# A change to a kernel

A Trainium2 kernel in Tile for eight cores. Each change is traced through the code before it is run; then its result is given, and at the end why.

## The inputs

From the reference program:

~~~python
D_MODEL = 1024
BATCH = 1
SEQ = 512
DEPTH = 1
N_HEADS = 8
HEAD_DIM = 64
ATTN_WIDTH = N_HEADS * HEAD_DIM
MOBA_BLOCK = 256
MOBA_TOPK = 3
Q_BLOCK = 128
POOL_WINDOWS = (2, 4, 8, 16)
N_POOL_GROUPS = 4
POOL_WIDTH = D_MODEL // 2
POOL_GROUP = POOL_WIDTH // N_POOL_GROUPS
N_BUCKETS = 32
MAX_DISTANCE = 128
D_FF = 2816
CONV_WIDTH = 3
N_BRANCHES = 2
ALPHA = (2.0 * DEPTH) ** 0.25
BETA = (8.0 * DEPTH) ** -0.25
LN_EPS = 1e-5
IN_COLS = 3 * ATTN_WIDTH + POOL_WIDTH + N_BRANCHES * D_MODEL
NEG = -1e30
kernel_name = "hybrid_moba_pool_gated_deepnorm"
_drawn_inputs = setup_float32
def setup_float32(seed: int = 0) -> dict:
    key = jax.random.key(0)
    ks = jax.random.split(key, 20)
    f32 = jnp.float32
    nrm = lambda k, shape, s: jax.random.normal(k, shape, f32) * s
    x = jax.random.normal(ks[0], (BATCH, SEQ, D_MODEL), f32)
    w_in = nrm(ks[1], (DEPTH, D_MODEL, IN_COLS), D_MODEL ** -0.5)
    col_scale = jnp.ones((IN_COLS,), f32).at[2 * ATTN_WIDTH:3 * ATTN_WIDTH].set(BETA)
    w_in = w_in * col_scale
    rel_bias = nrm(ks[2], (N_HEADS, N_BUCKETS), 0.5)
    w_pool_group = nrm(ks[3], (DEPTH, N_POOL_GROUPS, POOL_GROUP, POOL_GROUP), POOL_GROUP ** -0.5)
    pool_scale = 1.0 + nrm(ks[4], (DEPTH, POOL_WIDTH), 0.02)
    w_branch_attn = nrm(ks[5], (DEPTH, ATTN_WIDTH, D_MODEL), ATTN_WIDTH ** -0.5 * BETA)
    w_branch_pool = nrm(ks[6], (DEPTH, POOL_WIDTH, D_MODEL), POOL_WIDTH ** -0.5 * BETA)
    w_out = nrm(ks[7], (DEPTH, D_MODEL, D_MODEL), D_MODEL ** -0.5 * BETA)
    ln1_g = 1.0 + nrm(ks[8], (DEPTH, D_MODEL), 0.02)
    ln1_b = nrm(ks[9], (DEPTH, D_MODEL), 0.02)
    w_ffn_in = nrm(ks[10], (DEPTH, D_MODEL, 2 * D_FF), D_MODEL ** -0.5)
    conv_w = nrm(ks[11], (DEPTH, CONV_WIDTH, D_FF), CONV_WIDTH ** -0.5)
    conv_b = nrm(ks[12], (DEPTH, D_FF), 0.01)
    w_ffn_out = nrm(ks[13], (DEPTH, D_FF, D_MODEL), D_FF ** -0.5 * BETA)
    ln2_g = 1.0 + nrm(ks[14], (DEPTH, D_MODEL), 0.02)
    ln2_b = nrm(ks[15], (DEPTH, D_MODEL), 0.02)
    return {"x": x, "w_in": w_in, "rel_bias": rel_bias, "w_pool_group": w_pool_group,
            "pool_scale": pool_scale, "w_branch_attn": w_branch_attn, "w_branch_pool": w_branch_pool,
            "w_out": w_out, "ln1_g": ln1_g, "ln1_b": ln1_b, "w_ffn_in": w_ffn_in,
            "conv_w": conv_w, "conv_b": conv_b, "w_ffn_out": w_ffn_out,
            "ln2_g": ln2_g, "ln2_b": ln2_b}
def setup_float32(seed=0):
    import zlib
    import numpy as np
    out = dict(_drawn_inputs(seed))
    spreads = {}
    factors = {'rel_bias': 8.0,
     'pool_scale': 25.232,
     'w_branch_attn': 3.195,
     'ln1_g': 2.857,
     'ln1_b': 2.706,
     'conv_b': 22.808,
     'ln2_g': 8.253,
     'ln2_b': 8.231}
    for name, (base, spread) in spreads.items():
        noise = np.random.default_rng([zlib.crc32(name.encode()), seed]).standard_normal(out[name].shape)
        drawn = base * np.exp(spread * noise) if base else spread * noise
        out[name] = __import__('jax').numpy.asarray(drawn.astype(out[name].dtype))
    for name, factor in factors.items():
        out[name] = (out[name] * factor).astype(out[name].dtype)
    return out
def setup_inputs():
    return {k: jnp.asarray(v).astype(jnp.bfloat16) for k, v in setup_float32(0).items()}
~~~

## The kernel

This version passes the check below.

~~~python
import math
import ml_dtypes
import numpy as np
import concourse.bass as bass
from concourse import mybir
from concourse.libnrt import PhysicalAddress, logical_to_physical_core_id
from concourse.replica_groups import get_dma_mask_from_physical
BF = mybir.dt.bfloat16
F32 = mybir.dt.float32
ACT = mybir.ActivationFunctionType
ALU = mybir.AluOpType
AX = mybir.AxisListType
bf16 = ml_dtypes.bfloat16
S, D, H, HD = 512, 1024, 8, 64
FF = 2816
FC = FF // 8
NB = FC // 16
ALPHA = 2.0 ** 0.25
EPS = 1e-5
NF = 639
RA = 1.0 / ALPHA
def input_shard_spec():
    chip = ("core_a", "core_b", "hbm")
    return {"rel_bias": (chip, None), "w_branch_attn": (None, None, chip),
            "w_out": (None, None, "hbm"), "w_ffn_out": (None, None, chip)}
def _bucket_table():
    n = np.arange(0, 512)
    nf = np.maximum(n, 1).astype(np.float32)
    large = 16 + (np.log(nf / np.float32(16)) / np.float32(math.log(8.0)) * np.float32(16)).astype(np.int32)
    large = np.minimum(large, 31)
    return np.where(n < 16, n, large)
def _consts():
    bk = _bucket_table()
    oh = np.zeros((33, NF), np.float32)
    for i in range(NF):
        d = 511 - i
        if d < 0:
            oh[32, i] = 1
        else:
            oh[bk[d], i] = 1
    band = np.zeros((8, 128, 304), np.float32)
    k = np.arange(128)[:, None]
    j = np.arange(144)[None, :]
    for c in range(8):
        w = (2, 4, 8, 16)[c // 2]
        m = ((j - k >= 0) & (j - k < w)).astype(np.float32)
        dg = (j == k).astype(np.float32)
        first = m / np.minimum(j + 1, w) - dg
        fhi = first.astype(bf16).astype(np.float32)
        band[c, :, 0:144] = m / w - dg
        band[c, :, 144:288] = fhi
        band[c, :, 288:304] = (first - fhi)[:, :16]
    return oh.astype(bf16), band.astype(bf16)
def kernel(tc, ins, outs):
    nc = tc.nc
    out = outs[0]
    oneh_np, band_np = _consts()
    c_oneh = nc.inline_tensor(oneh_np, name="c_oneh")
    c_band = nc.inline_tensor(band_np, name="c_band")
    x, w_in = ins["x"], ins["w_in"]
    PSUM = bass.MemoryType.PSUM
    with (
        nc.allow_non_contiguous_dma(reason="small loads"),
        tc.tile_pool(name="w", bufs=1) as wp,
        tc.tile_pool(name="ps", bufs=8, space=PSUM) as pp,
    ):
        ctr = [0]
        def T(shape, dt=BF, name=None):
            ctr[0] += 1
            nm = name or f"t{ctr[0]}"
            return wp.tile(list(shape), dt, name=nm, tag=nm)
        def PS(shape=(128, 512), dt=F32):
            ctr[0] += 1
            return pp.tile(list(shape), dt, name=f"ps{ctr[0]}", tag="ps")
        def after(load, ev):
            tc.add_manual_dep(load.ins, ev.ins.name,
                              mybir.DependencyInfo(mybir.DependencyClass.Sync, mybir.DependencyReason.DATA),
                              reason="keep the DMA queues free for the exchange")
        nt = (8, 8, 6)
        mm = nc.tensor.matmul
        pid = nc.sync.partition_id()
        pair, side = pid // 2, pid % 2
        vpid = nc.vector.partition_id()
        vpair = vpid // 2
        xs = [T([128, D], name=f"x{i}") for i in range(4)]
        eye_t = T([128, 128], name="eye")
        anti_t = T([128, 128], name="anti")
        oneh = T([33, NF], name="oneh")
        rb = T([33, 1], name="rb")
        frow = T([1, NF + 1], name="frow")
        hank = T([128, 512], name="hank")
        wq = T([128, 8, 4, 64], name="wq")
        wg = T([128, 2, 8, 128], name="wg")
        band = T([128, 304], name="band")
        xo = T([128, 2, 256], name="xo")
        wpg = T([128, 4, 128], name="wpg")
        psc4 = T([4, 128], name="psc4")
        wbp = T([128, 4, 128], name="wbp")
        wba = T([128, 4, 128], name="wba")
        wo = T([128, 8, 512], name="wo")
        lnt = [T([128, 2, (256, 128)[i]], name=f"lnt{i}") for i in range(2)]
        cw4 = T([4, FC], name="cw4")
        wfi = T([128, 2, 8, FC], name="wfi")
        wfo = T([128, NB, 128], name="wfo")
        r_a = [T([128, 4, 256], name=f"r_a{i}") for i in range(2)]
        r_p = [T([128, 4, 256], name=f"r_p{i}") for i in range(2)]
        r_m = [T([128, 8, 64], name=f"r_m{i}") for i in range(2)]
        r_hh = [T([128, 2, 8, 2, 64], name=f"r_h{i}") for i in range(2)]
        r_h = [r_hh[k // 2][:, k % 2, :, :, :] for k in range(4)]
        r_g = [[T([128, n, 256], name=f"r_g{a}{i}") for i, n in enumerate(nt)] for a in range(2)]
        r_st = [T([128, 8, n, 6], F32, name=f"r_st{i}") for i, n in enumerate((2, 2, 1, 1, 1, 1))]
        r_fin = [T([128, 8, 128], name=f"r_fin{i}") for i in range(4)]
        shared = [*r_a, *r_p, *r_m, *r_hh, *r_g[0], *r_g[1], *r_st, *r_fin]
        eye, anti = eye_t[:], anti_t[:]
        with (
            tc.collective(replica_groups=[list(range(8))], shared_outs=[t[:] for t in shared], sems=20) as cc,
            tc.manual_schedule(),
        ):
            s_ap, s_m = [[cc.sems[0]] * 2, [cc.sems[1]] * 2], cc.sems[2:4]
            s_st, s_fin, s_h = cc.sems[4:10], cc.sems[10:14], cc.sems[14:17]
            s_g = [[cc.sems[17]] * 3, [cc.sems[18], *[cc.sems[19]] * 2]]
            wt = T([128, 256], name="wt")
            nc.vector.memset(wt[:], 0.0)
            nc.vector.memset(eye, 0.0)
            nc.vector.memset(anti, 0.0)
            nc.gpsimd.affine_select(out=eye, in_=eye, compare_op=ALU.not_equal, fill=1.0, base=0, pattern=[[-1, 128]], channel_multiplier=1)
            nc.gpsimd.affine_select(out=anti, in_=anti, compare_op=ALU.not_equal, fill=1.0, base=-127, pattern=[[1, 128]], channel_multiplier=1)
            eps = T([128, 1], F32, name="eps")
            nc.gpsimd.memset(eps[:], EPS * RA * RA)
            nc.vector.memset(rb[:], -1e30)
            nc.vector.memset(frow[:, NF:], 0.0)
            pidx = T([1, 4], F32, name="pidx")
            nc.vector.memset(pidx[:, bass.ds(vpair, 1)], 0.0)
            nc.scalar.dma_start(out=xs[1][:], in_=x[0, 128:256, :])
            nc.scalar.dma_start(out=rb[0:32, :], in_=ins["rel_bias"][0, :].unsqueeze(1))
            nc.scalar.dma_start(out=oneh[:], in_=c_oneh[:, :])
            nc.scalar.preload_act_table(ACT.Exp)
            chain = []
            def paced(ld):
                chain.append(ld)
                if len(chain) > depth[0]:
                    after(ld, chain[-1 - depth[0]])
                return ld
            depth = [4]
            def ldx(i):
                nc.sync.dma_start(out=xs[i][:], in_=x[0, i * 128:(i + 1) * 128, :])
            def ldq(t):
                nc.sync.dma_start(
                    out=wq[:, :, t, :],
                    in_=w_in[0, :, bass.ds(pid * 64 + t * 512, 64)].rearrange("(c p) n -> p c n", p=128))
            def ldg(t):
                nc.sync.dma_start(
                    out=wg[:, t, :, :],
                    in_=w_in[0, :, bass.ds(pid * 128 + 2048 + t * 1024, 128)].rearrange("(c p) n -> p c n", p=128))
            def ldo(c):
                paced(nc.sync.dma_start(
                    out=wo[:, 2 * c:2 * c + 2, :],
                    in_=ins["w_out"][0, c * 256:(c + 1) * 256, :].rearrange("(c p) n -> p c n", p=128)))
            def ldi(c2, s):
                paced(nc.sync.dma_start(
                    out=wfi[:, s, c2 * 2:(c2 + 1) * 2, :],
                    in_=ins["w_ffn_in"][0, c2 * 256:(c2 + 1) * 256, bass.ds(pid * FC + s * FF, FC)].rearrange("(c p) n -> p c n", p=128)))
            def ldln(i):
                nme = ("ln1_g", "ln1_b", "ln2_g", "ln2_b")[i]
                if i < 2:
                    src = ins[nme][0, bass.ds(side * 512, 512)].rearrange("(q n) -> q n", q=2).unsqueeze(1).to_broadcast([2, 64, 256])
                else:
                    src = ins[nme][0, bass.ds(pid * 128, 128)].unsqueeze(0).to_broadcast([128, 128])
                nc.sync.dma_start(out=lnt[i // 2][:, i % 2, :], in_=src)
            wfo_r = ins["w_ffn_out"][0].rearrange("(R f) n -> R f n", R=8)
            def ldwfo(t):
                src = wfo_r[:, 128 * t:128 * t + 16 * nt[t], :].rearrange("R (a b) n -> R a b n", a=16)
                paced(nc.sync.dma_start(out=wfo[:, 8 * t:8 * t + nt[t], :], in_=src.rearrange("R a b n -> R a (b n)")))
            warm_ps = PS()
            def warm(n):
                for _ in range(n):
                    mm(warm_ps[:, 0:256], wt[:, 0:128], wt[:], start=True, stop=True)
            xT = [T([128, 8, 128], name=f"xT{i}") for i in range(4)]
            qT = T([128, S], name="qT")
            kT = T([128, S], name="kT")
            nc.gpsimd.memset(qT[64:128, :], 0.0)
            nc.gpsimd.memset(kT[64:128, :], 0.0)
            def xtr(i):
                for c0, c1, cp in ((0, 5, nc.vector.tensor_copy), (5, 8, nc.scalar.copy)):
                    ps = PS([128, c1 - c0, 128], BF)
                    for c in range(c0, c1):
                        nc.tensor.transpose(ps[:, c - c0, :], xs[i][:, c * 128:(c + 1) * 128], eye)
                    cp(xT[i][:, c0:c1, :], ps[:])
            def qk(i):
                sl = slice(i * 128, (i + 1) * 128)
                ps = PS([128, 128])
                for c in range(8):
                    mm(ps[:], wq[:, c, 0:2, :], xT[i][:, c, :], start=(c == 0), stop=(c == 7))
                nc.scalar.mul(qT[0:64, sl], ps[0:64, :], 0.125)
                nc.scalar.copy(kT[0:64, sl], ps[64:128, :])
            ldx(0)
            ldq(0)
            ldq(1)
            ldx(2)
            warm(11)
            xtr(0)
            xtr(1)
            ldx(3)
            ldq(2)
            ldq(3)
            for i, n, cp in ((0, 320, nc.vector.tensor_copy), (320, NF - 320, nc.scalar.copy)):
                ps = PS()
                mm(ps[0:1, 0:n], rb[:], oneh[:, i:i + n], start=True, stop=True)
                cp(frow[:, i:i + n], ps[0:1, 0:n])
            f1 = frow[:, 0:512]
            hv = [list(q) for q in f1.ap]
            nc.sync.dma_start(out=hank[:], in_=bass.AP(tensor=f1.tensor, offset=f1.offset, ap=[hv[0], [1, 128], [1, 512]]))
            ldg(0)
            nc.sync.dma_start(out=band[:], in_=c_band[bass.ds(pid, 1), :, :].rearrange("o p f -> (o p) f"))
            nc.sync.dma_start(out=psc4[:], in_=ins["pool_scale"][0, :].rearrange("(g d) -> g d", g=4))
            nc.sync.dma_start(out=cw4[0:3, :], in_=ins["conv_w"][0, :, bass.ds(pid * FC, FC)])
            ldg(1)
            nc.sync.dma_start(out=cw4[3:4, :], in_=ins["conv_b"][:, bass.ds(pid * FC, FC)])
            ldln(0)
            ldln(1)
            nc.sync.dma_start(out=wpg[:], in_=ins["w_pool_group"][0].rearrange("g c d -> (g c) d").rearrange("(p b) d -> p b d", b=4))
            nc.sync.dma_start(out=wbp[:], in_=ins["w_branch_pool"][0, :, bass.ds(pid * 128, 128)].rearrange("(g p) n -> p g n", p=128))
            nc.sync.dma_start(out=wba[:], in_=ins["w_branch_attn"][0].rearrange("(p b) n -> p b n", b=4))
            ev = {}
            sps, pt_ps, o_ps, d_ps, vp_ps, g_ps = {}, {}, {}, {}, {}, {}
            nm = T([128, 4], F32, name="nm")
            P = {i: T([128, 128 * (i + 1)], name=f"P{i}") for i in range(4)}
            den = T([128, 4], F32, name="den")
            rinv = T([128, 4], F32, name="rinv")
            diag = T([128, 4, 128], name="diag")
            PT = {i: T([128, i + 1, 128], name=f"PT{i}") for i in range(4)}
            vpn = [T([128, 2, 128], name=f"vpn{a}") for a in range(2)]
            v1 = [t[:, :, 0:64] for t in vpn]
            pn = [t[:, :, 64:128] for t in vpn]
            tg = {(br, a): T([128, 256], name=f"tg{br}{a}") for br in range(2) for a in range(2)}
            dT = [T([128, 256], name=f"dT{a}") for a in range(2)]
            aT = [T([64, 256], name=f"aT{a}") for a in range(2)]
            m0, m1 = ([T([128, 256], name=f"{nme}{a}") for a in range(2)] for nme in ("m0", "m1"))
            mx = [T([128, 8, 64], name=f"mx{a}") for a in range(2)]
            def twice(ap):
                return ap.rearrange("p (P s) -> p P s", P=4).unsqueeze(2).to_broadcast([ap.shape[0], 4, 2, 64])
            def vp(i):
                a = i // 2
                if a not in vp_ps:
                    vp_ps[a] = PS([128, 2, 128])
                for c in range(8):
                    mm(vp_ps[a][:, i % 2, :], xT[i][:, c, :], wq[:, c, 2:4, :], start=(c == 0), stop=(c == 7))
            def vp_out(a):
                (nc.vector.tensor_copy, nc.scalar.copy)[a](vpn[a][:], vp_ps[a][:])
            def score_qk(i):
                n = 128 * (i + 1)
                ps = sps[i] = PS()
                mm(ps[:, 0:n], qT[:, i * 128:(i + 1) * 128], kT[:, 0:n], start=True, stop=False)
            def score_bias(i):
                n = 128 * (i + 1)
                mm(sps[i][:, 0:n], anti, hank[:, 384 - 128 * i:512], start=False, stop=True)
            def score(i):
                score_qk(i)
                score_bias(i)
            def smax(i):
                smax_m(i)
                smax_e(i)
            def smax_m(i):
                n = 128 * (i + 1)
                nc.vector.tensor_reduce(nm[:, i:i + 1], sps[i][:, 0:n], axis=AX.X, op=ALU.max, negate=True)
            def smax_e(i):
                n = 128 * (i + 1)
                nc.scalar.activation(P[i][:], sps[i][:, 0:n], ACT.Exp, bias=nm[:, i:i + 1], accum_out=den[:, i:i + 1])
            def sdiag(i):
                nc.vector.reciprocal(rinv[:, i:i + 1], den[:, i:i + 1])
                nc.vector.tensor_scalar(diag[:, i, :], eye, rinv[:, i:i + 1], 0.5 * RA, op0=ALU.mult, op1=ALU.mult)
            def ptr(i):
                pt_ps[i] = [PS([128, min(4, i + 1), 128])] if i < 3 else [PS([128, 2, 128]), PS([128, 2, 128])]
                for k in range(i + 1):
                    ps = pt_ps[i][0][:, k, :] if i < 3 else pt_ps[i][k // 2][:, k % 2, :]
                    mm(ps, P[i][:, k * 128:(k + 1) * 128], diag[:, i, :], start=True, stop=True)
            def pv(i, ks):
                a = i // 2
                if a not in o_ps:
                    o_ps[a] = PS([128, 256])
                for k in ks:
                    mm(o_ps[a][0:64, (i % 2) * 128:(i % 2 + 1) * 128], v1[k // 2][:, k % 2, :], PT[i][:, k, :],
                       start=(k == 0), stop=(k == i), tile_position=(0, 0), skip_group_check=True)
            def gate(br, a, c0=0, c1=8):
                if c0 == 0:
                    g_ps[br, a] = PS([128, 256])
                for c in range(c0, c1):
                    for i in range(2):
                        mm(g_ps[br, a][:, i * 128:(i + 1) * 128], wg[:, br, c, :], xT[2 * a + i][:, c, :],
                           start=(c == 0 and i == 0), stop=(c == 7 and i == 1), skip_group_check=True)
                if c1 == 8:
                    nc.scalar.activation(tg[br, a][:], g_ps[br, a][:], ACT.Tanh, scale=0.5)
            def send_a(a):
                ev["a", a] = (nc.vector.tensor_copy, nc.scalar.copy)[a](aT[a][:], o_ps[a][0:64, :])
                cc.remote_dma_broadcast_einops(r_a[a][:], aT[a][:], remote_sem=s_ap[a][0],
                                               repeat="R (a b) s -> S (R a) b s", sizes=dict(b=4))
            def diff_pv(a):
                i = 2 * a + 1
                d_ps[a] = ps = PS([128, 256])
                def d(lw, rw, c0, **kw):
                    mm(ps[64:128, c0:c0 + rw.shape[1]], lw, rw, tile_position=(0, 64), skip_group_check=True, **kw)
                if a == 0:
                    d(pn[0][:, 0, :], band[:, 144:288], 0, start=True, stop=False)
                    pv(i, (0,))
                    d(pn[0][:, 0, :], band[:, 288:304], 0, start=False, stop=False)
                else:
                    d(pn[1][:, 0, :], band[:, 0:144], 0, start=True, stop=False)
                    pv(i, (0,))
                    d(pn[0][:, 1, :], band[:, 128:144], 0, start=False, stop=False)
                d(pn[a][:, 1, :], band[:, 0:128], 128, start=False, stop=True)
                pv(i, range(1, i + 1))
                ev["d", a] = nc.scalar.copy(dT[a][64:128, :], ps[64:128, :])
                cc.remote_dma_broadcast_einops(r_p[a][:], dT[a][64:128, :], remote_sem=s_ap[a][1],
                                               repeat="R (a b) s -> S (R a) b s", sizes=dict(b=4))
            def branch_pool(a):
                if a == 1:
                    cc.wait_inc(s_ap[1][0], 32, acquire=[r_p[1][:], r_a[1][:]])
                yp = PS([128, 256])
                for b in range(4):
                    mm(yp[:], wc[:, b, :], r_p[a][:, b, :], start=(b == 0), stop=(b == 3))
                nc.vector.scalar_tensor_tensor(m1[a][:], tg[1, a][:], 1.0, yp[:], op0=ALU.add, op1=ALU.mult)
            def branch_mm(a):
                ya = PS([128, 256])
                for b in range(4):
                    mm(ya[:], wba[:, b, :], r_a[a][:, b, :], start=(b == 0), stop=(b == 3))
                return ya
            def branch_att(a, ya):
                nc.vector.scalar_tensor_tensor(m0[a][:], tg[0, a][:], 1.0, ya[:], op0=ALU.add, op1=ALU.mult)
            def branch_mix(a):
                ev["m", a] = nc.vector.tensor_tensor(mx[a][:].rearrange("p (P d) s -> p P d s", d=2), twice(m0[a][:]), twice(m1[a][:]), op=ALU.add)
                cc.remote_dma_broadcast_einops(r_m[a][:], mx[a][:], remote_sem=s_m[a], rearrange="R p S s -> S p R s")
            qk(0)
            qk(1)
            xtr(2)
            score_qk(0)
            xtr(3)
            qk(2)
            score_qk(1)
            qk(3)
            vp(0)
            score_bias(1)
            smax(1)
            score_bias(0)
            smax(0)
            score(3)
            sdiag(1)
            sdiag(0)
            vp(1)
            vp_out(0)
            gate(0, 0, 0, 4)
            ptr(1)
            nc.vector.tensor_copy(PT[1][:], pt_ps[1][0][:])
            score(2)
            ptr(0)
            gate(0, 0, 4, 6)
            nc.vector.tensor_copy(PT[0][:], pt_ps[0][0][:])
            diff_pv(0)
            pv(0, (0,))
            send_a(0)
            ldo(0)
            after(chain[-1], ev["a", 0])
            ldln(2)
            ldo(1)
            ldln(3)
            for q in range(2):
                nc.sync.dma_start(out=xo[q * 64:(q + 1) * 64, :, :],
                                  in_=x[0].rearrange("(a t) n -> t a n", a=2)[bass.ds(pair * 64, 64), :, bass.ds(side * 512 + q * 256, 256)])
            ldo(2)
            ldo(3)
            smax_m(3)
            gate(0, 0, 6, 8)
            gate(1, 0, 0, 3)
            sc_ps = PS([128, 4, 4], BF)
            nc.tensor.transpose(sc_ps[:, 0, :], psc4[:], eye_t[0:4, 0:4])
            psc = T([128, 4], name="psc")
            nc.vector.tensor_copy(psc[:], sc_ps[:, 0, :])
            wt_ps = PS([128, 4, 128], BF)
            for b in range(4):
                nc.tensor.transpose(wt_ps[:, b, :], wpg[:, b, :], eye)
            wpT = T([128, 4, 128], name="wpT")
            nc.scalar.copy(wpT[:], wt_ps[:])
            smax_e(3)
            sw = T([128, 4, 128], name="sw")
            nc.vector.tensor_tensor(sw[:], wbp[:], psc[:].unsqueeze(2).to_broadcast([128, 4, 128]), op=ALU.mult)
            smax(2)
            gate(1, 0, 3, 8)
            vp(2)
            wc_ps = PS([128, 4, 128])
            for b in range(4):
                for g in range(4):
                    mm(wc_ps[32 * g:32 * g + 32, b, :], wpT[:, b, 32 * g:32 * g + 32], sw[:, g, :],
                       start=True, stop=True, tile_position=(0, 32 * g), skip_group_check=True)
            wc = T([128, 4, 128], name="wc")
            nc.vector.tensor_scalar(wc[:], wc_ps[:], 0.5 * RA, None, op0=ALU.mult)
            sdiag(3)
            sdiag(2)
            vp(3)
            vp_out(1)
            cc.wait_inc(s_ap[0][0], 32, acquire=[r_p[0][:], r_a[0][:]])
            ya = branch_mm(0)
            branch_att(0, ya)
            branch_pool(0)
            branch_mix(0)
            ptr(3)
            nc.scalar.copy(PT[3][:, 2:4, :], pt_ps[3][1][:])
            nc.scalar.copy(PT[3][:, 0:2, :], pt_ps[3][0][:])
            ptr(2)
            nc.vector.tensor_copy(PT[2][:], pt_ps[2][0][:])
            gate(0, 1)
            diff_pv(1)
            pv(2, range(3))
            send_a(1)
            gate(1, 1, 0, 4)
            def z_start(r, ws):
                z = PS([128, 256])
                for i, w in enumerate(ws):
                    mm(z[:], w, r, start=(i == 0), stop=False, skip_group_check=True)
                return z
            def z_add(z, lw, rw, last):
                for q in range(2):
                    mm(z[q * 64:(q + 1) * 64, :], lw, rw[:, q * 256:(q + 1) * 256],
                       start=False, stop=last, tile_position=(0, 64 * q), skip_group_check=True)
            class Norm:
                def __init__(self, z, ln, a):
                    self.z, self.ln, self.k = z, ln, 2 * ln + a
                    nme = f"l{ln}{a}"
                    self.m = T([128, 2], F32, name=nme + "m")
                    self.mu = self.m[:, 0:1]
                    self.st = T([128, 6], F32, name=nme + "st")
                    self.rs = T([128, 1], F32, name=nme + "rs")
                    self.t = T([128, 256], name=nme + "t")
                    self.o = T([128, 256], name=nme + "o")
                def stats(self):
                    ev["st", self.k] = nc.vector.bn_stats(self.st[:], self.z[:])
                def share(self):
                    r = r_st[self.k]
                    for dst, src in ((r[:, :, 0, :], self.st[:]), (r[64:128, :, 1, :], self.st[0:64, :]), (r[0:64, :, 1, :], self.st[64:128, :])):
                        cc.remote_dma_broadcast_einops(dst, src, remote_sem=s_st[self.k], repeat="R p s -> S p R s")
                def gather(self):
                    cc.wait_inc(s_st[self.k], 48, acquire=[r_st[self.k][:]])
                def mean(self):
                    r = r_st[self.k][:].rearrange("p (P h) w s -> p P (h w s)", h=2)[:, bass.ds(vpair, 1), :]
                    nc.vector.bn_aggr(self.m[:], r.rearrange("p o (g s) -> p (o g) s", s=6))
                    nc.scalar.activation(self.rs[:], self.m[:, 1:2], ACT.Abs_reciprocal_sqrt, bias=eps[:])
                def center(self):
                    nc.vector.scalar_tensor_tensor(self.t[:], self.z[:], self.mu, lnt[self.ln][:, 0, :], op0=ALU.subtract, op1=ALU.mult)
                def scale(self, i, n):
                    sl = slice(i * n, (i + 1) * n)
                    nc.vector.scalar_tensor_tensor(self.o[:, sl], self.t[:, sl], self.rs[:], lnt[self.ln][:, 1, sl], op0=ALU.mult, op1=ALU.add)
            class RowNorm:
                def __init__(self, zs, js, k):
                    self.zs, self.js, self.k, n = zs, js, k, len(js)
                    nme = f"r{k}"
                    self.m = T([128, n, 2], F32, name=nme + "m")
                    self.st = T([128, n, 6], F32, name=nme + "st")
                    self.rs = T([128, n], F32, name=nme + "rs")
                    self.t = T([128, n, 128], name=nme + "t")
                    for i, j in enumerate(js):
                        o2[j] = T([128, 128], name=f"o2{j}")
                def stats(self):
                    for i, z in enumerate(self.zs):
                        nc.vector.bn_stats(self.st[:, i, :], z)
                def share(self):
                    cc.remote_dma_broadcast_einops(r_st[self.k][:], self.st[:], remote_sem=s_st[self.k], repeat="R p n s -> S p R n s")
                def mean(self):
                    cc.wait_inc(s_st[self.k], 16, acquire=[r_st[self.k][:]])
                    for i in range(len(self.js)):
                        nc.vector.bn_aggr(self.m[:, i, :], r_st[self.k][:, :, i, :])
                    nc.scalar.activation(self.rs[:], self.m[:, :, 1], ACT.Abs_reciprocal_sqrt, bias=eps[:])
                def center(self):
                    for i, z in enumerate(self.zs):
                        nc.vector.scalar_tensor_tensor(self.t[:, i, :], z, self.m[:, i, 0:1], lnt[1][:, 0, :], op0=ALU.subtract, op1=ALU.mult)
                def scale(self):
                    for i, j in enumerate(self.js):
                        nc.vector.scalar_tensor_tensor(o2[j][:], self.t[:, i, :], self.rs[:, i:i + 1], lnt[1][:, 1, :], op0=ALU.mult, op1=ALU.add)
            o2 = {}
            hres = [T([128, 256], name=f"hres{a}") for a in range(2)]
            def residual(a):
                src = r_hh[a][:].rearrange("p i (P h) q s -> p i h q P s", h=2)
                src = src[:, bass.ds(vpid % 2, 1), bass.ds(vpid // 4, 1), bass.ds(vpid // 2 % 2, 1), :, :]
                nc.vector.tensor_copy(hres[a][:].rearrange("p (P s) -> p P s", P=4), src.rearrange("p i h q P s -> p (i h q P) s"))
            def z2_start(z, a, i):
                mm(z, hres[a][:, i * 128:(i + 1) * 128], eye, start=True, stop=False, skip_group_check=True)
            z1 = [z_start(xo[:, 0, :], [eye])]
            def project(a):
                cc.wait_inc(s_m[a], 16, acquire=[r_m[a][:]])
                for c in range(8):
                    z_add(z1[a], r_m[a][:, c, :], wo[:, c, :], c == 7)
            A = Norm(z1[0], 0, 0)
            def hsend(a, i):
                hps = PS([128, 128], BF)
                nc.tensor.transpose(hps[:], h1[a][:, i * 128:(i + 1) * 128], eye)
                hT = T([128, 2, 64], name=f"hT{a}{i}")
                ev["h", a, i] = (nc.scalar.copy, nc.vector.tensor_copy)[a](hT[:].rearrange("p q r -> p (q r)"), hps[:])
                k = a * 2 + i
                cc.remote_dma_broadcast_einops(r_h[k][:], hT[:], remote_sem=s_h[min(k, 2)], repeat="R p q s -> S p R q s")
            fps, cv, tail, ge, gT = {}, {}, {}, {}, {}
            def ffn_in(a, s, t, i):
                n = nt[t] * 16
                if (a, s, t) not in fps:
                    fps[a, s, t] = PS([128, 256])
                r = r_h[2 * a + i][:].rearrange("p (P h) q s -> p h q P s", h=2)
                for h in range(2):
                    for q in range(2):
                        mm(fps[a, s, t][0:n, :], wfi[:, s, 4 * h + 2 * q + i, 128 * t:128 * t + n], r[:, h, q, :, :],
                           start=(i == 0 and h == 0 and q == 0), stop=(i == 1 and h == 1 and q == 1))
            def conv(a, t):
                n = nt[t] * 16
                ps = fps[a, 0, t]
                c = cv[a, t] = T([128, 256], F32, name=f"cv{a}{t}")
                nc.scalar.activation(c[0:n, :], ps[0:n, :], ACT.Identity, bias=cw[0:n, t, 3:4], scale=cw[0:n, t, 2:3])
                if a == 0:
                    tail[t] = T([128, 2], F32, name=f"tail{t}")
                    nc.vector.tensor_copy(tail[t][0:n, :], ps[0:n, 254:256])
                def tap(k, d):
                    nc.vector.scalar_tensor_tensor(c[0:n, d:], ps[0:n, 0:256 - d], cw[0:n, t, k:k + 1], c[0:n, d:], op0=ALU.mult, op1=ALU.add)
                    if a == 1:
                        nc.vector.scalar_tensor_tensor(c[0:n, 0:d], tail[t][0:n, 2 - d:2], cw[0:n, t, k:k + 1], c[0:n, 0:d], op0=ALU.mult, op1=ALU.add)
                tap(1, 1)
                tap(0, 2)
            def gelu(a, t):
                n = nt[t] * 16
                ge[a, t] = T([128, 256], BF, name=f"ge{a}{t}")
                nc.scalar.activation(ge[a, t][0:n, :], cv[a, t][0:n, :], ACT.Gelu)
            def glu(a, t):
                n = nt[t] * 16
                g = gT[a, t] = T([n, 256], BF, name=f"gT{a}{t}")
                nc.vector.scalar_tensor_tensor(g[:], fps[a, 1, t][0:n, :], RA, ge[a, t][0:n, :], op0=ALU.mult, op1=ALU.mult)
                cc.remote_dma_broadcast_einops(r_g[a][t][:], g[:], remote_sem=s_g[a][t],
                                               repeat="R (a b) s -> S (R a) b s", sizes=dict(a=16))
            project(0)
            A.stats()
            A.share()
            gate(1, 1, 4, 8)
            gates = {(0, 0): ev["m", 0], (0, 1): ev["a", 1], (0, 3): ev["st", 0]}
            for s in range(2):
                for c2 in range(4):
                    if (s, c2) < (1, 2):
                        ldi(c2, s)
                        if (s, c2) in gates:
                            after(chain[-1], gates[s, c2])
            nc.scalar.preload_act_table(ACT.Abs_reciprocal_sqrt)
            nc.scalar.preload_act_table(ACT.Abs_reciprocal_sqrt)
            branch_pool(1)
            ya = branch_mm(1)
            A.gather()
            A.mean()
            branch_att(1, ya)
            A.center()
            z1.append(z_start(xo[:, 1, :], [eye]))
            B = Norm(z1[1], 0, 1)
            h1 = [A.o, B.o]
            cw_ps = PS([128, 3, 4], BF)
            cw = T([128, 3, 4], F32, name="cw")
            for t in range(3):
                nc.tensor.transpose(cw_ps[0:16 * nt[t], t, :], cw4[:, 128 * t:128 * t + 16 * nt[t]], eye_t[0:4, 0:4])
            branch_mix(1)
            warm(8)
            A.scale(0, 128)
            A.scale(1, 128)
            nc.vector.tensor_copy(cw[:, 0:2, :], cw_ps[:, 0:2, :])
            nc.vector.tensor_copy(cw[0:96, 2, :], cw_ps[0:96, 2, :])
            hsend(0, 0)
            hsend(0, 1)
            ldi(2, 1)
            after(chain[-1], ev["h", 0, 1])
            project(1)
            B.stats()
            for k in range(2):
                cc.wait_inc(s_h[k], 16, acquire=[r_h[k][:]])
            ffn_in(0, 0, 0, 0)
            B.share()
            ldi(3, 1)
            after(chain[-1], ev["st", 1])
            for t in range(3):
                ldwfo(t)
                after(chain[-1], ev["st", 1])
            ffn_in(0, 0, 1, 0)
            ffn_in(0, 0, 2, 0)
            ffn_in(0, 0, 0, 1)
            B.gather()
            B.mean()
            B.center()
            B.scale(0, 128)
            B.scale(1, 128)
            nc.scalar.preload_act_table(ACT.Gelu)
            ffn_in(0, 0, 1, 1)
            ffn_in(0, 0, 2, 1)
            hsend(1, 0)
            hsend(1, 1)
            ffn_in(0, 1, 0, 0)
            ffn_in(0, 1, 0, 1)
            cc.wait_inc(s_h[2], 32, acquire=[r_h[k][:] for k in range(2, 4)])
            for t in range(3):
                conv(0, t)
            gelu(0, 0)
            glu(0, 0)
            for t in range(1, 3):
                gelu(0, t)
                for i in range(2):
                    ffn_in(0, 1, t, i)
                glu(0, t)
            residual(0)
            for i in range(2):
                ffn_in(1, 0, 0, i)
            conv(1, 0)
            for i in range(2):
                ffn_in(1, 0, 1, i)
            conv(1, 1)
            gelu(1, 0)
            for i in range(2):
                ffn_in(1, 1, 0, i)
            glu(1, 0)
            for i in range(2):
                ffn_in(1, 0, 2, i)
            conv(1, 2)
            gelu(1, 1)
            for i in range(2):
                ffn_in(1, 1, 1, i)
            glu(1, 1)
            gelu(1, 2)
            nc.scalar.preload_act_table(ACT.Abs_reciprocal_sqrt)
            for i in range(2):
                ffn_in(1, 1, 2, i)
            glu(1, 2)
            residual(1)
            def ffn_out(z, a, i, t):
                if i == 0:
                    if a == 1 and t < 2:
                        cc.wait_inc(s_g[1][t], (16, 32)[t], acquire=[r[:] for r in (r_g[1][0:1], r_g[1][1:3])[t]])
                    elif t == 0:
                        cc.wait_inc(s_g[0][0], 48, acquire=[r[:] for r in r_g[0]])
                for b in range(nt[t]):
                    mm(z, r_g[a][t][:, b, i * 128:(i + 1) * 128], wfo[:, 8 * t + b, :],
                       start=False, stop=(t == 2 and b == nt[2] - 1), skip_group_check=True)
            def deliver(j):
                cc.remote_dma_broadcast_einops(r_fin[j][:], o2[j][:], remote_sem=s_fin[j], repeat="R p f -> S p R f")
                cc.wait_inc(s_fin[j], 16, acquire=[r_fin[j][:]])
                nc.sync.dma_start(out=out[0, 128 * j:128 * (j + 1), :], in_=r_fin[j][:].rearrange("p R f -> p (R f)"))
            def deliver_direct(js):
                for arm in tc.SwitchCoreId([mybir.EngineType.Pool, mybir.EngineType.SP]):
                    rank = arm.logical % 8
                    chip = arm.logical - rank
                    dst = logical_to_physical_core_id(chip)
                    pa = PhysicalAddress.from_phys(dst)
                    for j in js:
                        cc.remote_dma(r_fin[j][:, rank, :], o2[j][:],
                                      remote_sem=s_fin[j], pid=pa.pnc, routing_id=pa.rid,
                                      dma_engine_mask=get_dma_mask_from_physical(arm.pa.phys, dst))
                    if rank == 0:
                        inc = sum(bin(get_dma_mask_from_physical(logical_to_physical_core_id(chip + r), dst)).count("1") for r in range(8))
                        for j in js:
                            cc.wait_inc(s_fin[j], inc, acquire=[r_fin[j][:]])
                            nc.sync.dma_start(out=out[0, 128 * j:128 * (j + 1), :], in_=r_fin[j][:].rearrange("p R f -> p (R f)"))
            def finish(n):
                n.center()
                n.scale()
            N = []
            for j in range(4):
                z = PS([128, 128])[:]
                z2_start(z, j // 2, j % 2)
                for t in range(3):
                    ffn_out(z, j // 2, j % 2, t)
                if j == 2:
                    N[j - 1].mean()
                N.append(RowNorm([z], (j,), 2 + j))
                N[j].stats()
                N[j].share()
                if j in (1, 3):
                    N[j - 1].mean()
                if j > 0:
                    finish(N[j - 1])
                    if j < 3:
                        deliver(j - 1)
            N[3].mean()
            finish(N[3])
            deliver_direct((2, 3))
~~~

## The check

Each version is built for the chip and then run in the instruction-level simulator with its race detector on. The run must end, and the outputs must be finite and agree with the reference within bounds. A version can fail by a data race, a semaphore race, a deadlock, NaN or inf, wrong values, a read of memory that it has not written, or a refusal by the build. The simulator fills memory that was never written with NaN and refuses most reads of bytes that still belong to an earlier tile. Tile gives a tile its slot at its first write; tiles of one tag take their slots in the order in which the code first writes them, while other ready work may be reordered; a deadlock over slots is found when the kernel is built.

## Change 1, to the kernel above

~~~diff
--- before.py
+++ after.py
@@ -214,12 +214,10 @@
             nc.sync.dma_start(out=band[:], in_=c_band[bass.ds(pid, 1), :, :].rearrange("o p f -> (o p) f"))
             nc.sync.dma_start(out=psc4[:], in_=ins["pool_scale"][0, :].rearrange("(g d) -> g d", g=4))
             nc.sync.dma_start(out=cw4[0:3, :], in_=ins["conv_w"][0, :, bass.ds(pid * FC, FC)])
+            nc.sync.dma_start(out=wpg[:], in_=ins["w_pool_group"][0].rearrange("g c d -> (g c) d").rearrange("(p b) d -> p b d", b=4))
+            nc.sync.dma_start(out=wbp[:], in_=ins["w_branch_pool"][0, :, bass.ds(pid * 128, 128)].rearrange("(g p) n -> p g n", p=128))
             ldg(1)
             nc.sync.dma_start(out=cw4[3:4, :], in_=ins["conv_b"][:, bass.ds(pid * FC, FC)])
-            ldln(0)
-            ldln(1)
-            nc.sync.dma_start(out=wpg[:], in_=ins["w_pool_group"][0].rearrange("g c d -> (g c) d").rearrange("(p b) d -> p b d", b=4))
-            nc.sync.dma_start(out=wbp[:], in_=ins["w_branch_pool"][0, :, bass.ds(pid * 128, 128)].rearrange("(g p) n -> p g n", p=128))
             nc.sync.dma_start(out=wba[:], in_=ins["w_branch_attn"][0].rearrange("(p b) n -> p b n", b=4))
             ev = {}
             sps, pt_ps, o_ps, d_ps, vp_ps, g_ps = {}, {}, {}, {}, {}, {}
@@ -357,19 +355,15 @@
             diff_pv(0)
             pv(0, (0,))
             send_a(0)
-            ldo(0)
-            after(chain[-1], ev["a", 0])
-            ldln(2)
-            ldo(1)
-            ldln(3)
             for q in range(2):
-                nc.sync.dma_start(out=xo[q * 64:(q + 1) * 64, :, :],
-                                  in_=x[0].rearrange("(a t) n -> t a n", a=2)[bass.ds(pair * 64, 64), :, bass.ds(side * 512 + q * 256, 256)])
-            ldo(2)
-            ldo(3)
-            smax_m(3)
+                xl = nc.sync.dma_start(out=xo[q * 64:(q + 1) * 64, :, :],
+                                       in_=x[0].rearrange("(a t) n -> t a n", a=2)[bass.ds(pair * 64, 64), :, bass.ds(side * 512 + q * 256, 256)])
+                after(xl, ev["a", 0])
+            for c in range(4):
+                ldo(c)
+            for i in range(4):
+                ldln(i)
             gate(0, 0, 6, 8)
-            gate(1, 0, 0, 3)
             sc_ps = PS([128, 4, 4], BF)
             nc.tensor.transpose(sc_ps[:, 0, :], psc4[:], eye_t[0:4, 0:4])
             psc = T([128, 4], name="psc")
@@ -379,12 +373,11 @@
                 nc.tensor.transpose(wt_ps[:, b, :], wpg[:, b, :], eye)
             wpT = T([128, 4, 128], name="wpT")
             nc.scalar.copy(wpT[:], wt_ps[:])
-            smax_e(3)
             sw = T([128, 4, 128], name="sw")
             nc.vector.tensor_tensor(sw[:], wbp[:], psc[:].unsqueeze(2).to_broadcast([128, 4, 128]), op=ALU.mult)
-            smax(2)
-            gate(1, 0, 3, 8)
+            smax(3)
             vp(2)
+            gate(1, 0)
             wc_ps = PS([128, 4, 128])
             for b in range(4):
                 for g in range(4):
@@ -392,25 +385,23 @@
                        start=True, stop=True, tile_position=(0, 32 * g), skip_group_check=True)
             wc = T([128, 4, 128], name="wc")
             nc.vector.tensor_scalar(wc[:], wc_ps[:], 0.5 * RA, None, op0=ALU.mult)
+            smax(2)
+            cc.wait_inc(s_ap[0][0], 32, acquire=[r_p[0][:], r_a[0][:]])
+            ya = branch_mm(0)
             sdiag(3)
+            branch_att(0, ya)
+            branch_pool(0)
+            branch_mix(0)
             sdiag(2)
             vp(3)
             vp_out(1)
-            cc.wait_inc(s_ap[0][0], 32, acquire=[r_p[0][:], r_a[0][:]])
-            ya = branch_mm(0)
-            branch_att(0, ya)
-            branch_pool(0)
-            branch_mix(0)
             ptr(3)
             nc.scalar.copy(PT[3][:, 2:4, :], pt_ps[3][1][:])
             nc.scalar.copy(PT[3][:, 0:2, :], pt_ps[3][0][:])
             ptr(2)
             nc.vector.tensor_copy(PT[2][:], pt_ps[2][0][:])
             gate(0, 1)
-            diff_pv(1)
-            pv(2, range(3))
-            send_a(1)
-            gate(1, 1, 0, 4)
+            nc.scalar.preload_act_table(ACT.Abs_reciprocal_sqrt)
             def z_start(r, ws):
                 z = PS([128, 256])
                 for i, w in enumerate(ws):
@@ -491,7 +482,7 @@
                 hps = PS([128, 128], BF)
                 nc.tensor.transpose(hps[:], h1[a][:, i * 128:(i + 1) * 128], eye)
                 hT = T([128, 2, 64], name=f"hT{a}{i}")
-                ev["h", a, i] = (nc.scalar.copy, nc.vector.tensor_copy)[a](hT[:].rearrange("p q r -> p (q r)"), hps[:])
+                ev["h", a, i] = nc.vector.tensor_copy(hT[:].rearrange("p q r -> p (q r)"), hps[:])
                 k = a * 2 + i
                 cc.remote_dma_broadcast_einops(r_h[k][:], hT[:], remote_sem=s_h[min(k, 2)], repeat="R p q s -> S p R q s")
             fps, cv, tail, ge, gT = {}, {}, {}, {}, {}
@@ -531,21 +522,19 @@
             project(0)
             A.stats()
             A.share()
-            gate(1, 1, 4, 8)
-            gates = {(0, 0): ev["m", 0], (0, 1): ev["a", 1], (0, 3): ev["st", 0]}
-            for s in range(2):
-                for c2 in range(4):
-                    if (s, c2) < (1, 2):
-                        ldi(c2, s)
-                        if (s, c2) in gates:
-                            after(chain[-1], gates[s, c2])
-            nc.scalar.preload_act_table(ACT.Abs_reciprocal_sqrt)
-            nc.scalar.preload_act_table(ACT.Abs_reciprocal_sqrt)
-            branch_pool(1)
-            ya = branch_mm(1)
+            diff_pv(1)
+            pv(2, range(3))
+            send_a(1)
+            gate(1, 1, 0, 7)
+            gates = {0: ev["m", 0], 3: ev["a", 1]}
+            for c2 in range(4):
+                ldi(c2, 0)
+                if c2 in gates:
+                    after(chain[-1], gates[c2])
             A.gather()
             A.mean()
-            branch_att(1, ya)
+            nc.scalar.preload_act_table(ACT.Tanh)
+            gate(1, 1, 7, 8)
             A.center()
             z1.append(z_start(xo[:, 1, :], [eye]))
             B = Norm(z1[1], 0, 1)
@@ -554,42 +543,43 @@
             cw = T([128, 3, 4], F32, name="cw")
             for t in range(3):
                 nc.tensor.transpose(cw_ps[0:16 * nt[t], t, :], cw4[:, 128 * t:128 * t + 16 * nt[t]], eye_t[0:4, 0:4])
-            branch_mix(1)
-            warm(8)
             A.scale(0, 128)
             A.scale(1, 128)
+            hsend(0, 0)
+            hsend(0, 1)
+            branch_pool(1)
+            branch_att(1, branch_mm(1))
+            branch_mix(1)
+            nc.scalar.preload_act_table(ACT.Abs_reciprocal_sqrt)
             nc.vector.tensor_copy(cw[:, 0:2, :], cw_ps[:, 0:2, :])
             nc.vector.tensor_copy(cw[0:96, 2, :], cw_ps[0:96, 2, :])
-            hsend(0, 0)
-            hsend(0, 1)
-            ldi(2, 1)
-            after(chain[-1], ev["h", 0, 1])
+            warm(4)
+            for c2 in range(4):
+                ldi(c2, 1)
+                after(chain[-1], ev["h", 0, 1])
+            for k in range(2):
+                cc.wait_inc(s_h[k], 16, acquire=[r_h[k][:]])
+            for t in range(3):
+                ffn_in(0, 0, t, 0)
             project(1)
             B.stats()
-            for k in range(2):
-                cc.wait_inc(s_h[k], 16, acquire=[r_h[k][:]])
-            ffn_in(0, 0, 0, 0)
             B.share()
-            ldi(3, 1)
-            after(chain[-1], ev["st", 1])
+            depth[0] = 3
             for t in range(3):
                 ldwfo(t)
                 after(chain[-1], ev["st", 1])
-            ffn_in(0, 0, 1, 0)
-            ffn_in(0, 0, 2, 0)
-            ffn_in(0, 0, 0, 1)
+            for t in range(3):
+                ffn_in(0, 0, t, 1)
             B.gather()
             B.mean()
             B.center()
             B.scale(0, 128)
             B.scale(1, 128)
             nc.scalar.preload_act_table(ACT.Gelu)
-            ffn_in(0, 0, 1, 1)
-            ffn_in(0, 0, 2, 1)
+            ffn_in(0, 1, 0, 0)
+            ffn_in(0, 1, 0, 1)
             hsend(1, 0)
             hsend(1, 1)
-            ffn_in(0, 1, 0, 0)
-            ffn_in(0, 1, 0, 1)
             cc.wait_inc(s_h[2], 32, acquire=[r_h[k][:] for k in range(2, 4)])
             for t in range(3):
                 conv(0, t)
~~~

### Trace

1. The diff in order.
 - Prologue: `wpg` and `wbp` loads move ahead of `ldg(1)`; `ldln(0)` and `ldln(1)` leave.
 - After `send_a(0)`: the `xo` loads come first, gated on `ev["a", 0]`; then four `ldo`, then four `ldln`. `smax_m(3)` and `gate(1, 0, 0, 3)` leave.
 - Scores: `smax(3)` is whole after `sw`, `gate(1, 0)` is whole after `vp(2)`, and `smax(2)` follows `wc`.
 - Branch 0: the `s_ap[0]` wait and `branch_mm(0)` come before `sdiag(3)`; `vp(3)` and `vp_out(1)` follow `branch_mix(0)`.
 - `diff_pv(1)`, `pv(2, ...)` and `send_a(1)` move behind `A.share()`; an `Abs_reciprocal_sqrt` preload takes their place.
 - `hsend`: the copy is always on VectorE.
 - Middle: `gate(1, 1)` splits 0-7 and 7-8; a new `gates` dict serves `ldi`; branch 1 moves behind `hsend(0, *)`; `warm(8)` becomes `warm(4)`.
 - Tail: `ffn_in(0, 0, t, 0)` for all t precedes `project(1)`; `depth[0] = 3`; `ffn_in(0, 1, 0, *)` precedes `hsend(1, *)`.

2. Is a moved load issued after its reader? `wpg` and `wbp` load in the prologue, before the `wt_ps` transposes and `sw`. `xo` is loaded before `z_start(xo[:, 0, :], [eye])`. `lnt[0]` is filled by `ldln(0)` and `ldln(1)` before `A.center()`; `lnt[1]` is first read in RowNorm. `wo` is complete before `project(0)`. Each read still has its writer ahead of it in the code, under the same name.

3. Can SP's new gates close a cycle? The `xl` loads wait on `ev["a", 0]`, VectorE's copy of `o_ps[0]`. That copy needs `xs`, `wq`, `wg`, `hank`, `eye` and `band`, all issued earlier, so SP holds up nothing the copy needs. `ldi(0, 0)` waits on `ev["m", 0]`, which needs `wba`, `wbp`, `wpg`, `psc4` and `wg`, all in the prologue. `ldi(3, 0)` waits on `ev["a", 1]`. That key is now set by `send_a(1)` just above the dict, so there is no KeyError. Its PE predecessors include `project(0)`, which needs `wo` and `xo`, both queued before any `ldi`. `ldi(c2, 1)` waits on `ev["h", 0, 1]`, which needs `lnt[0]`, queued before `ldi`. `ldwfo` waits on `ev["st", 1]`; `project(1)` and, in front of it on PE, `ffn_in(0, 0, t, 0)` need `wo` and the s=0 half of `wfi`, both queued earlier. No cycle forms.

4. Pacing indices. `ldo` fills chain entries 0-3: length 4 is not above 4, so no dependency. `ldi(0, 0)` is the fifth: `chain[-5]` is entry 0. The last s=1 load, entry 11, waits on entry 7. With `depth[0] = 3`, `ldwfo(0)` is entry 12 and waits on `chain[-4]`, entry 9; `ldwfo(2)` is entry 14 and waits on 11. Every target is an earlier DMA.

5. Are names defined for branch 0 in its new place? `branch_att(0, ya)` reads `tg[0, 0]`, finished by `gate(0, 0, 6, 8)`. `branch_pool(0)` reads `wc`, now two statements above, and `tg[1, 0]` from the whole `gate(1, 0)`. `sdiag(3)` has `den` from `smax(3)`; `sdiag(2)` has it from `smax(2)`. `vp_out(1)` writes `vpn[1]` before `diff_pv(1)` reads `pn[1]` and `v1[1]`. All are written first.

6. Branch 1. `gate(1, 1, 0, 7)` allocates `g_ps[1, 1]` because c0 is 0, and runs c=0..6; c1 is 7, so no tanh yet. `gate(1, 1, 7, 8)` runs c=7 with stop at i=1, then the tanh. Only c=0, i=0 starts; i=1 finds clear bits in its columns and overwrites, as the Trainium skill states for a matmul without `first_mm`. PE issues nothing between the halves. `tg[1, 1]` precedes `branch_pool(1)`, and `tg[0, 1]` comes from `gate(0, 1)`. The call `branch_att(1, branch_mm(1))` follows the wait that acquires both `r_p[1]` and `r_a[1]`.

7. Can the cores wait for each other forever? New order: send p0, a0; wait `s_ap[0]` for 32; send m0; wait `s_m[0]` for 16; send three statistics; send p1, a1; wait `s_st[0]` for 48; send h00, h01; wait `s_ap[1]` for 32; send m1; wait `s_h[0]`, `s_h[1]` for 16 each; wait `s_m[1]`; send B's three; wait 48; send h10, h11; wait `s_h[2]` for 32. Every send precedes its wait, and no send needed by a wait lies behind that wait. Moving p1 and a1 behind the `s_m[0]` wait is safe because m0 depends only on p0 and a0. The counts 32 and 48 match two and three sends at 16 each; each phase keeps its own semaphore, so no wait can be met early by another phase.

8. PSUM slots: eight, tag `ps`, with `warm_ps` live until its last `warm`. After `send_a(0)`: warm, sps3, sps2, g00, four. `sc_ps` and `wt_ps` bring at most six. After `smax(3)`: warm, sps2, vp1, then g10 and `wc_ps`, five. At `branch_mm(0)` and `yp`: warm, vp1, ya, yp. At `ptr(3)`: warm, two tiles, then pt2, g01. At `diff_pv(1)`: warm, z1[0], d1, o1; then g11. At `cw_ps`: warm, z1[1], cw, plus two hps: five. `branch_pool(1)` and `branch_mm(1)` add yp and ya while hps are already copied.

9. `cw_ps` is now read after branch 1 on VectorE. Does anything needed to reach that copy allocate beyond eight? With warm, z1[1], cw, hps twice, yp and ya all counted, the sum is seven. The copies then release `cw_ps` before `ffn_in`.

10. FFN slots: three `fps[0, 0, t]` plus z1[1], then `fps[0, 1, 0]`, two hps: seven at most, with `warm_ps` gone after `warm(4)`. The remaining order is that of the unchanged tail. No tile's first write needs a slot that only a later step can free.

11. Accumulation over the moved project. `z1[1]` is started, then `ffn_in` writes other banks, then `project(1)` adds with `start=False`. No start falls in its bank, so its bits survive. `o_ps[1]`: `pv(3)` ends before `pv(2)` starts in that bank, and no matmul adds to `pv(3)` afterwards.

12. ScalarE tables and the operand change. Preloads: `Abs_reciprocal_sqrt`, used by `A.mean()`; Tanh before the last gate; `Abs_reciprocal_sqrt` again before `B.mean()`; Gelu after. A function missing from the active set gives garbage, the Trainium skill warns, but every activation finds its set named last. The `hsend` copy is VectorE reading bf16 PSUM into SBUF, a read that the Trainium skill allows at element alignment.

13. Weighing: no fault survives. The riskiest new access is `branch_pool(1)` reading `r_p[1]` after the late p1 send; it is closed by `cc.wait_inc(s_ap[1][0], 32, ...)` with both sends ahead of it. The next is slot pressure, which peaks at seven of eight. The forecast is that the version passes.

Verdict before the run: it passes the check (chance of passing: 87 in 100).

### Result

The version passed the check.

## Why change 1 passed

A near version read memory that it had not written, or went out of bounds:

~~~text
concourse.bass_interp.WorkerFailure: Worker process crashed during simulation: 1 (exit code 1), 4 (exit code 1), 5 (exit code 1), 8 (exit code 1)
Worker 1 raised RuntimeError: Attempt to read data for sbuf tensor m01_267 (id: 86) accessed memory that's uninitialized
(The other workers' errors are in this exception's `raised`, and on stderr.)
~~~

From that version to this one:

~~~diff
--- before.py
+++ after.py
@@ -544,5 +544,4 @@
             for t in range(3):
                 nc.tensor.transpose(cw_ps[0:16 * nt[t], t, :], cw4[:, 128 * t:128 * t + 16 * nt[t]], eye_t[0:4, 0:4])
-            branch_mix(1)
             A.scale(0, 128)
             A.scale(1, 128)
~~~

The edit moves `branch_pool(1)` and `branch_att(1, branch_mm(1))` from ahead of `A.center()` to behind `hsend(0, 1)`. They are the only writers of `m1[1]` and `m0[1]`, which `branch_mix(1)` adds into `mx[1]` and broadcasts. In the kernel before the change, `branch_mix(1)` stood just after the `cw4` transposes and was safe because both writers came earlier.

This version deletes that early call and keeps one `branch_mix(1)` directly after `branch_att(1, branch_mm(1))`, so both operands are written in the code before the read.

The near version differs only by keeping the old `branch_mix(1)` as well, ahead of `A.scale(0, 128)`. There `m0[1]` has no writer yet, so no dependency can hold the read back. The message names `m01_267`, and `m01` is what `name=f"{nme}{a}"` builds for `m0` with `a` equal to 1.

The deciding rule comes from the check: memory that was never written is filled with NaN, and a version can fail by a read of it. The message confirms it for this tile. The other inputs hold too: `branch_pool(1)` states `cc.wait_inc(s_ap[1][0], 32, ...)` for `r_p[1]` and `r_a[1]`, and `gate(1, 1, 7, 8)` writes `tg[1, 1]` before it.

On a chip. No chip run of this version is shown, and a pass in the simulator leaves that open.

The trace in hindsight. The forecast was right. Step 6 came nearest: it checked `tg[1, 1]`, `tg[0, 1]` and the acquired receive buffers before the moved branch 1 calls. No step asked who writes `m0[1]` and `m1[1]` before `branch_mix(1)`, or noted that the early call is deleted, and step 13 put the risk in `r_p[1]`.

One step is false. Step 5 says `wc` is "now two statements above"; between its `tensor_scalar` and `branch_pool(0)` stand `smax(2)`, the wait, `branch_mm(0)`, `sdiag(3)` and `branch_att(0, ya)`, so it is the sixth statement above. The order still holds.

The passed check settles the doubts about slots, at the build, and about cycles.

To carry over. When a change moves the calls that write a stage's operands behind the call that reads them, check that the call that reads them moved too and that no copy of it remains at the old place, ahead of the writers.
